# A change to a kernel

A Trainium2 kernel in raw Bass. Each change is traced through the code before it is run; then its result is given, and at the end why.

## The inputs

From the reference program:

~~~python
D_MODEL = 1024
BATCH = 1
SEQ = 256
DEPTH = 1
DA_HEADS = 8
DA_HEAD_DIM = 64
DA_V_DIM = 2 * DA_HEAD_DIM
DA_QK_W = DA_HEADS * 2 * DA_HEAD_DIM
DA_V_W = DA_HEADS * DA_V_DIM
Q_BLOCK = 128
DIL_PAIRS = ((128, 1), (512, 4), (2048, 16))
DIL_HEADS_PER_GROUP = 4
DIL_HEADS = DIL_HEADS_PER_GROUP * len(DIL_PAIRS)
DIL_HEAD_DIM = 64
DIL_W = DIL_HEADS * DIL_HEAD_DIM
DIL_OUT_W = DIL_HEADS_PER_GROUP * DIL_HEAD_DIM
N_BRANCH = 2
IN_COLS = 2 * DA_QK_W + DA_V_W + 3 * DIL_W + N_BRANCH * D_MODEL
ROPE_THETA = 500000.0
ROT_DIM = 16
D_FF = 2816
EPS = 1e-6
NEG = -1e30
N_META = 16
D_HY = 512
HY_GROUPS = 8
HY_SHORT = 3
HY_EMB = 33
HY_BANDS = (HY_EMB - 1) // 2
HY_FFN = 64
HY_TARGET = 1e-2
HY_DECAY_HI = 0.3
HY_DECAY_LO = 1.5
D_RG = 1024
RG_HEADS = 8
RG_HEAD_DIM = D_RG // RG_HEADS
RG_CONV = 4
RG_C = 8.0
PEER_HEADS = 8
N_KEYS = 128
N_EXPERTS = N_KEYS * N_KEYS
D_KEY = 256
D_HALF = D_KEY // 2
PEER_TOPK = 16
PEER_CHUNK = 16
D_IN = 3 * D_HY + 2 * D_RG + 2 * D_MODEL
def setup_inputs(seed=0):
    out = dict(first_inputs(seed))
    for name, value in second_inputs(seed + 1).items():
        if name != "x":
            out[name + "_2"] = value
    return out
def setup_inputs(seed=0):
    import zlib
    import numpy as np
    out = dict(_drawn_inputs(seed))
    spreads = {}
    factors = {'g_final_2': 8.287,
     'g_mix_2': 2.815,
     'b_gate_2': 7.675,
     'hy_conv_b_2': 2.895,
     'hy_b1_2': 2.889,
     'hy_freq_2': 8.0,
     'rg_gate_b_2': 27.47,
     'g_ffn_2': 30.728,
     'rg_conv_b_2': 6.03}
    for name, (base, spread) in spreads.items():
        noise = np.random.default_rng([zlib.crc32(name.encode()), seed]).standard_normal(out[name].shape)
        drawn = base * np.exp(spread * noise) if base else spread * noise
        out[name] = __import__('jax').numpy.asarray(drawn.astype(out[name].dtype))
    for name, factor in factors.items():
        out[name] = (out[name] * factor).astype(out[name].dtype)
    return out
~~~

## The kernel

This version passes the check below. Parts that the changes do not touch are left out, as marked.

~~~python
import math
from contextlib import ExitStack
import numpy as np
import concourse.bass as bass
from concourse import mybir
F32 = mybir.dt.float32
F32R = mybir.dt.float32r
I32 = mybir.dt.int32
U32 = mybir.dt.uint32
ALU = mybir.AluOpType
ACT = mybir.ActivationFunctionType
AX = mybir.AxisListType
P = 128
D = 1024
KT = D // P
T = 256
# ... lines 17 to 21 left out
DA_H = 8
DH = 64
DIL = ((1, 64), (4, 64), (16, 64))
DIL_H = 4
# ... lines 26 to 33 left out
RT = D // P
# ... lines 35 to 42 left out
STAGES = [
    ("ffn1", 3 * FT), ("qk", 28), ("va", KT), ("vd", KT), ("gates", 16), ("proj_b", 2), ("proj_a", 8),
    ("out1", 8), ("ffn2", 3 * FT), ("rgx", 8), ("hyena", 12), ("rggate", 4), ("rgg", 8), ("gl", 16),
    ("hyout", 4), ("rgout", 8), ("out2", 8), ("wq", 16), ("experts", 2 * NK),
]
START, N_CHUNKS = {}, 0
for _name, _n in STAGES:
    START[_name] = N_CHUNKS
    N_CHUNKS += _n
def _split_plan():
    by, hi, lo, before = [], [], [], []
    made = {"hi": 0, "pool": 0, "dve": 0}
    for name, n in STAGES:
        for r in range(n):
            c = START[name] + r
            who = "pool"
            if name in ("proj_b", "rggate", "hyout"):
# ... lines 60 to 95 left out
def build(nc, x_d, meta_d, pos_d, stream_d, cols_d, w1_d, w2_d, w3_d, zt_d, decay_d, dft_d, idft_d, mask_d, sq_d, keys_d, out_d):
    with ExitStack() as ctx:
# ... lines 98 to 123 left out
        oa_parts = over("oa_parts", "arena", 9472, [P, 2, DA_H, T])
        ffn_part = over("ffn_part", "arena", 9472 + 2 * DA_H * T, [P, 2, 2, T])
        merged_parts = over("merged_parts", "arena", 19712, [P, 2, KT, T])
        merged2_parts = over("merged2_parts", "arena", RT * (2 * L + T), [P, 2, KT, T])
        gg_parts = over("gg_parts", "arena", RT * (3 * L + 2 * T), [P, 2, RT, T])
        peer_split = over("peer_split", "aux", 0, [P, NW * CW + 4 * T])
        ps = ctx.enter_context(nc.psum_tensor("ps", [P, 8, 512], F32))
# ... lines 131 to 176 left out
        va, vd = s.take(2, D), s.take(2, 3 * DIL_H * DH)
# ... lines 178 to 180 left out
        da_at, ot = s.take(2, 2 * T), s.take(DA_H, T)
# ... lines 182 to 187 left out
        oa = s.take(DA_H, T)
        s.take(DA_H, T)
        merged = s.take(KT, T)
        s = Space(arena)
        rgx = s.take(RT, L)
        xc = [s.take(RT, L), s.take(RT, T)]
        r_g = [s.take(RT, L), s.take(RT, T)]
        i_g = [s.take(RT, L), s.take(RT, T)]
        m_g = [s.take(RT, L), s.take(RT, T)]
        hu = s.take(12, L)
        gg = s.take(RT, T)
# ... lines 199 to 201 left out
        s = Space(arena, RT * L)
# ... lines 203 to 226 left out
        chunk_done = sem("chunk_done")
# ... lines 228 to 256 left out
        in2_copied, hy_conv, rg_conv, vx_ready = sem("in2_copied"), sem("hy_conv"), sem("rg_conv"), sem("vx_ready")
# ... lines 258 to 276 left out
        def gate_bank(n):
            return ps[:, 4 + n % 2 if n < DA_H else 7 if n == 14 else 6, 0:T]
# ... lines 279 to 302 left out
        def gl_tile(pe, tile, m):
            pe.wait_ge(in2_copied, 5 * RT + RT + m - 1)
            tile(START["gl"] + m, ps[:, 4 + m % 2, 0:T], lambda k: (h_parts[0][:, k, NM:L], h_parts[1][:, k, NM:L])).then_inc(chunk_done, 1)
# ... lines 306 to 323 left out
        def _(pool):
# ... lines 325 to 348 left out
            run(START["rgx"], START["rggate"] - START["rgx"])
            run(START["rgg"], START["hyout"] - START["rgg"])
# ... lines 351 to 365 left out
        def _(act_e):
# ... lines 367 to 371 left out
            A = nc.scalar.activation
# ... lines 373 to 375 left out
            def squares(n, src, w, ready=None):
                if n:
                    act_e.wait_ge(ssq_ready, n)
                for k in range(KT):
                    if ready is not None:
                        act_e.wait_ge(x_ready, ready + k + 1)
                    A(sq[:, k, 0:w], src(k), ACT.Square).then_inc(sq_ready, 1)
            def root(n, w):
                act_e.wait_ge(var_ready, n + 1)
                for p, c in token_tiles(w):
                    ins = A(root_t[0:p, c], root_t[0:p, c], ACT.Sqrt)
                ins.then_inc(std_ready, 1)
            def hi(c, i=0, step=0):
# ... lines 389 to 391 left out
                A(hi_part(c), ring[:, c % NS, :], ACT.Copy).then_inc(hi_ready, 1)
            todo = [0]
            def hi_to(c):
                for n in range(todo[0], c + 1):
                    if BY[n]:
                        hi(n)
                todo[0] = c + 1
            def input_hi(ready, w=T):
                for k in range(KT):
                    act_e.wait_ge(h_ready, ready + k + 1)
                    A(h_parts[0][:, k, L - w:L], h[:, k, L - w:L], ACT.Copy).then_inc(h_hi, 1)
# ... lines 403 to 405 left out
            hi_to(NW - 1)
# ... lines 407 to 417 left out
            A(rope_s, ang, ACT.Sin).then_inc(rope_sin, 1)
            A(rope_c, angq, ACT.Sin).then_inc(rope_sin, 1)
            def ffn(f, base):
                def one(done, buf):
                    act_e.wait_ge(chunk_done, done)
                    A(silu[:, buf, :], ps[:, 4 + buf, 0:T], ACT.Silu).then_inc(silu_ready, 1)
                hi_to(base + 3)
                if f:
                    act_e.wait_ge(act_ready, FT - 1)
                one(base + 2, 0)
                hi_to(base + 5)
                if f:
                    act_e.wait_ge(act_ready, FT)
                one(base + 4, 1)
                with act_e.Fori(0, (FT - 2) // 2) as i:
                    for m in (2, 3):
                        for r in range(3 * m, 3 * m + 3):
                            hi(base + r, i, 6)
                        act_e.wait_ge(act_ready, i * 2 + (f * FT + m - 1))
                        one(i * 6 + (base + 3 * m + 1), m % 2)
                todo[0] = base + 3 * FT
                hi_to(base + 3 * FT + 1)
            ffn(0, START["ffn1"])
            act_e.dma_start(mask, mask_d).then_inc(loaded_mask, 16)
            act_e.wait_ge(chunk_done, START["qk"])
            squares(1, acc, T)
            root(1, T)
            hi_to(START["qk"] + 2)
            squares(2, lambda k: real(x, k), T, 0)
            root(2, T)
            act_e.wait_ge(ssq_ready, 3)
            input_hi(KT)
            def between(n):
                if n == 0:
                    act_e.wait_ge(lam_sum, 1)
                    A(small[:, 4:6], ps[:, 0, 0:2], ACT.Exp).then_inc(lam_exp, 1)
                    act_e.wait_ge(lam_e, 1)
                    A(small[:, 16:32], small[:, 32:48], ACT.Exp, scale=-1.0).then_inc(lam_exp, 1)
                if n in (3, 6):
                    act_e.wait_ge(flt_arg, n // 3)
                    A(hdn[0:FW, :], arg[0:FW, :], ACT.Sin).then_inc(flt_sin, 1)
            for n in range(28):
                act_e.wait_ge(chunk_done, START["qk"] + n + 1)
                if n >= 2:
                    act_e.wait_ge(qk_ready, n - 1)
                A(raw[:, n % 2, :], ps[:, 4 + n % 2, 0:T], ACT.Copy).then_inc(raw_copied, 1)
                hi_to(START["qk"] + n + 3)
                between(n)
            hi_to(START["vd"] + 2)
            act_e.wait_ge(chunk_done, START["vd"])
            for b in range(4):
                A(va[:, b // 2, (b % 2) * 512:(b % 2 + 1) * 512], ps[:, b, :], ACT.Copy).then_inc(v_copied, 1)
            hi_to(START["gates"] + 2)
            def da_exps(hd):
                act_e.wait_ge(da_nbias, hd + 1)
                if hd >= 2:
                    act_e.wait_ge(da_mixed, 2 * (hd - 1))
                for c in range(2):
                    for q in range(2):
                        A(da_p[:, hd % 2, 2 * c + q, :], ps[:, 2 * (hd % 2) + c, q * T:(q + 1) * T], ACT.Exp,
                          bias=small[:, 64 + 8 * (hd % 2) + 2 * c + q:65 + 8 * (hd % 2) + 2 * c + q], scale=DH ** -0.5,
                          accum_out=small[:, 80 + 8 * (hd % 2) + 2 * c + q:81 + 8 * (hd % 2) + 2 * c + q]).then_inc(da_exp, 1)
            def gate_copy(n):
                act_e.wait_ge(chunk_done, START["gates"] + n + 1)
                A(sg[:, n, :], gate_bank(n), ACT.Copy).then_inc(gate_copied, 1)
                hi_to(START["gates"] + n + 3)
            da_exps(0)
            for hd in range(DA_H):
                if hd + 1 < DA_H:
                    da_exps(hd + 1)
                gate_copy(hd)
                act_e.wait_ge(da_turned, hd + 1)
                if hd >= 2:
                    act_e.wait_ge(da_out, hd - 1)
                A(da_at[:, hd % 2, :], ps[:, 6, :], ACT.Copy).then_inc(da_tcopied, 1)
            def dl_exps(j):
                act_e.wait_ge(dl_nbias, j + 1)
                o = 98 + 10 * (j % 2)
                for q in range(2):
                    A(dl_p[j % 2][:, :, q, :], dl_p[j % 2][:, :, q, :], ACT.Exp, bias=small[:, o + 2 + q:o + 3 + q], scale=DH ** -0.5,
                      accum_out=small[:, o + 6 + q:o + 7 + q]).then_inc(dl_exp, 1)
            dl_exps(0)
            gate_copy(DA_H)
# ... lines 501 to 511 stand in the diff
            act_e.wait_ge(sub_var, 1)
            A(sub_root_t, sub_root_t, ACT.Sqrt).then_inc(sub_std, 1)
            for n in range(13, 16):
                gate_copy(n)
            hi_to(START["proj_a"] + 2)
            for hd in range(DA_H):
                act_e.wait_ge(oa_ready, hd + 1)
                A(oa_parts[:, 0, hd, :], oa[:, hd, :], ACT.Copy).then_inc(oa_hi, 1)
            act_e.wait_ge(gate_copied, 2 * KT)
            A(sg[:, :, :], sg[:, :, :], ACT.Sigmoid).then_inc(sg_ready, 1)
            for n in range(KT):
                hi_to(START["proj_a"] + n + 3)
                act_e.wait_ge(merged_ready, n + 1)
                A(merged_parts[:, 0, n, :], merged[:, n, :], ACT.Copy).then_inc(merged_hi, 1)
            hi_to(START["ffn2"] + 1)
            act_e.wait_ge(chunk_done, START["ffn2"])
            squares(3, acc, T)
            hi_to(START["ffn2"] + 2)
            root(3, T)
            squares(4, lambda k: real(x, k), T, 1 * KT)
            root(4, T)
            act_e.wait_ge(ssq_ready, 5)
            input_hi(2 * KT)
            ffn(1, START["ffn2"])
            act_e.wait_ge(chunk_done, START["rgx"])
            squares(5, acc, T)
            hi_to(START["rgx"] + 2)
            root(5, T)
            act_e.wait_ge(loaded_const, 16 * N_CONST)
            squares(6, lambda k: x[:, k, :], L, 2 * KT)
            root(6, L)
            act_e.wait_ge(ssq_ready, 7)
            input_hi(3 * KT, L)
            for n in range(RT):
# ... lines 546 to 552 stand in the diff
                    for t in range(RT):
# ... lines 554 to 561 stand in the diff
            act_e.wait_ge(sp_ready, 2)
            act_e.wait_ge(in2_copied, RT + 4 * RT)
# ... lines 564 to 574 stand in the diff
                for t in range(RT):
                    A(r_g[d][:, t, :], r_g[d][:, t, :], ACT.Exp, scale=small[:, 176 + 8 * d + t:177 + 8 * d + t]).then_inc(decay_ready, 1)
            for n in range(4, RT):
                rgg_gelu(n)
            for d in range(2):
                act_e.wait_ge(rg_den, d + 1)
                A(m_g[d][:, :, :], m_g[d][:, :, :], ACT.Sqrt).then_inc(rg_sqrt, 1)
            for n in range(16):
                act_e.wait_ge(chunk_done, START["gl"] + n + 1)
                A(sgl[:, n, :], ps[:, 4 + n % 2, 0:T], ACT.Sigmoid, bias=col("b_gate_2", n)).then_inc(in2_copied, 1)
                if n < 13:
                    hi_to(START["gl"] + n + 3)
            act_e.wait_ge(rg_ready, 1)
            A(gg_parts[:, 0, :, :], gg[:, :, :], ACT.Copy).then_inc(gg_hi, 1)
            hi_to(START["rgout"] + 2)
            for n in range(KT):
                hi_to(START["rgout"] + n + 3)
                act_e.wait_ge(merged2_ready, n + 1)
                A(merged2_parts[:, 0, n, :], merged2[:, n, :], ACT.Copy).then_inc(merged2_hi, 1)
            hi_to(START["wq"] + 1)
            squares(7, lambda k: real(x, k), T, 3 * KT)
            act_e.dma_start(keys, keys_d).then_inc(loaded_keys, 16)
            root(7, T)
            hi_to(START["wq"] + 2)
            act_e.wait_ge(ssq_ready, 8)
            input_hi(4 * KT)
            def scores_out(g):
                for t in range(2):
                    act_e.wait_ge(sc_out, 2 * g + t + 1)
                    A(sc[:, t, 4 * g:4 * g + 4, :].rearrange("p a b -> p (a b)"), ps[:, 2 * t + g % 2, :], ACT.Copy).then_inc(sc_copied, 1)
            for n in range(16):
                act_e.wait_ge(chunk_done, START["wq"] + n + 1)
                A(pq[:, n, :], ps[:, 4 + n % 2, 0:T], ACT.Copy).then_inc(pq_copied, 1)
                if n and n % 4 == 0:
                    scores_out(n // 4 - 1)
                hi_to(START["wq"] + n + 3)
            scores_out(3)
            base = START["experts"]
            def ahead(e, dst, i=0, step=0):
                n = base + e + 1
                act_e.wait_ge(chunk_done, i * step + n if step else n)
                A(dst, ps[:, 4 + e % 2, 0:T], ACT.Gelu_apprx_tanh).then_inc(gelu_ready, 1)
                if e + NW <= expert_v(0):
                    hi(base + e + NW, i, step)
            hi_to(base + NW - 1)
            with act_e.Fori(0, NA // 6 - 1) as i:
                for m in range(6):
                    ahead(m, gates_all[:, bass.ds(i * 6 + m, 1), :].rearrange("p a t -> p (a t)"), i, 6)
            act_e.wait_ge(cv_ready, 2)
            A(ew[:, 2, :, :], ew[:, 2, :, :], ACT.Exp).then_inc(ce_ready, 1)
            for e in range(NA - 6, NA):
                ahead(e, gates_all[:, e, :])
            def weigh(q, i=0, step=0):
                act_e.wait_ge(ab_raw, i * step + (q + 1) if step else q + 1)
                for m in range(4):
                    t = 4 * q + m
                    g = gt[:, bass.ds(i * (4 * step) + t, 1)] if step else gt[:, t:t + 1]
                    ins = A(sel_a[:, q % 4, m, :], sel_a[:, q % 4, m, :], ACT.Copy, scale=g)
                ins.then_inc(ab_ready, 1)
            def gates_out(q, i=0, step=0):
                act_e.wait_ge(g_token, i * step + (q + 1) if step else q + 1)
                t = bass.ds(i * (4 * step) + 4 * q, 4) if step else slice(4 * q, 4 * q + 4)
                A(gates_all[:, NA:NK, t], ps[:, 4 + q % 4, :].rearrange("p (t e) -> p e t", t=4)[:, NA:NK, :], ACT.Copy).then_inc(g_copied, 1)
            act_e.wait_ge(ewt_ready, 3)
            weigh(0)
            weigh(1)
            with act_e.Fori(0, QUADS // 4 - 1) as i:
                for m in range(4):
                    weigh(m + 2, i, 4)
                    gates_out(m, i, 4)
            for q in range(QUADS - 4, QUADS):
                if q + 2 < QUADS:
                    weigh(q + 2)
                gates_out(q)
            hi(base + expert_v(1))
            hi(base + expert_v(2))
            with act_e.Fori(0, NA // 6) as i:
                for m in range(6):
                    hi(base + NA + NW + m, i, 6)
            def expert(done, buf):
                act_e.wait_ge(chunk_done, done)
                A(ge_p[:, buf, :], ps[:, 4 + buf, 0:T], ACT.Gelu_apprx_tanh).then_inc(gelu_ready, 1)
# ... lines 657 to 669 left out
        def _(dve):
# ... lines 671 to 827 left out
            for hd in range(DA_H):
                if hd + 1 < DA_H:
# ... lines 830 to 833 left out
            dve.wait_ge(da_mixed, 2 * DA_H)
# ... lines 835 to 856 left out
            da_take(DA_H - 1)
            dl_max(1)
            dl_probs(0)
            for j in range(DIL_H):
                if j + 1 < DIL_H:
                    dl_probs(j + 1)
                dl_take(j)
                if j + 2 < DIL_H:
# ... lines 865 to 867 left out
            V.tensor_scalar(sub_root_t, ps[:, 0, 0:2 * DA_H], f / P, f * EPS, ALU.mult, ALU.add).then_inc(sub_var, 1)
            dve.wait_ge(sub_std, 1)
            V.reciprocal(sub_rstd_t, sub_root_t).then_inc(sub_rstd, 1)
            for hd in range(DA_H):
                dve.wait_ge(sub_spread, hd // 2 + 1)
                V.scalar_tensor_tensor(oa[:, hd, :], ot[:, hd, :], col("g_subln"), acc(hd), ALU.mult, ALU.mult).then_inc(oa_ready, 1)
            for hd in range(DA_H):
# ... lines 875 to 896 left out
            for n in range(RT):
                dve.wait_ge(in2_copied, n + 1)
                for d in range(2):
                    w = [col("rg_conv_w_2", (4 * d + j) * RT + n) for j in range(4)]
                    dst = xc[d][:, n, :]
                    src = rgx[:, n, :] if d == 0 else rgx[:, n, NM:L]
                    link(V.tensor_scalar(dst, src, w[0], col("rg_conv_b_2", d * RT + n), ALU.mult, ALU.add))
# ... lines 904 to 922 left out
            for d in range(2):
                dve.wait_ge(rg_tanh, RT * (d + 1))
# ... lines 925 to 929 left out
            dve.wait_ge(decay_ready, 2 * RT)
            for d in range(2):
# ... lines 932 to 936 left out
                for t in range(RT):
# ... lines 938 to 942 left out
            dve.wait_ge(in2_copied, RT + 4 * RT + RT)
            V.tensor_tensor(gg[:, :, :], gg[:, :, :], m_g[1][:, :, :], ALU.mult).then_inc(rg_ready, 1)
# ... lines 945 to 959 left out
            V.tensor_tensor(gg_parts[:, 1, :, :], gg[:, :, :], gg_parts[:, 0, :, :].bitcast(F32), ALU.subtract).then_inc(gg_lo, 1)
            dve.wait_ge(in2_copied, RT + 4 * RT + RT + 16)
# ... lines 962 to 1091 left out
        def _(pe):
# ... lines 1093 to 1107 left out
            def tile(c, out, parts, ready=None):
                low(c)
                for k in range(KT):
                    if ready:
                        pe.wait_ge(ready[0], ready[1] + k + 1)
                    ins = product(out, c, k * P, parts(k), k == 0, k == KT - 1)
                return ins
            def h_real(k):
# ... lines 1116 to 1135 left out
            def ffn(f, base):
                def first(j, buf, i=0, step=0):
                    for half in range(2):
                        c = ffn_up(base, j) - 1 + half
                        low(c, i, step)
                        for k in range(KT):
                            if j == 0 and half == 0:
                                pe.wait_ge(h_lo, f * 2 * KT + k + 1)
                            ins = product(ps[:, 4 + buf, half * T:(half + 1) * T], c, k * P, h_real(k), k == 0, k == KT - 1)
# ... lines 1145 to 1190 left out
                    ins.then_inc(flt_pe, 1)
                if n in (17, 20, 23):
                    m = (n - 17) // 3
                    f0, fn = LT[m]
                    pe.wait_ge(flt_k, 6 + 2 * m)
                    for d, src in ((0, ksum), (1, kdif)):
                        for k, (t0, tn) in enumerate(LT):
                            ins = M(ps[0:fn, 1 + d, :], dft[0:tn, k, d, f0:f0 + fn], src[0:tn, k, :], start=(k == 0), stop=(k == 2))
                    ins.then_inc(flt_pe, 1)
            pe.wait_ge(lam_prod, 2)
            M(ps[:, 0, 0:2], ones, small[:, 0:2], start=True, stop=True).then_inc(lam_sum, 1)
            for n in range(28):
                if n >= 2:
                    pe.wait_ge(raw_copied, n - 1)
                tile(START["qk"] + n, ps[:, 4 + n % 2, 0:T], h_real, (h_lo, KT) if n == 0 else None).then_inc(chunk_done, 1)
                if n:
                    swap_tile(n - 1)
                between(n)
            swap_tile(27)
            pe.wait_ge(flt_k, 12)
            pe.wait_ge(lam_exp, 1)
            for name, width, b0 in (("va", D, 0), ("vd", 3 * DIL_H * DH, 4)):
                if b0:
                    pe.wait_ge(qk_ready, 28)
                for k in range(KT):
                    c = START[name] + k
                    low(c)
                    for t in range(2):
                        tokens = slice(NM + t * P, NM + (t + 1) * P)
                        for n in range(2):
                            w = min(512, width - 512 * n)
                            for m, (a, b) in enumerate(((0, hi_part(c)), (0, ring_lo[:, c % NS, :]), (1, hi_part(c)))):
                                ins = M(ps[:, b0 + 2 * t + n, 0:w], h_parts[a][:, k, tokens], b[:, n * 512:n * 512 + w], start=(k == 0 and m == 0), stop=(k == KT - 1 and m == 2))
                    ins.then_inc(chunk_done, 1)
            pe.wait_ge(v_copied, 8)
            def da_score(hd):
                if hd >= 2:
                    pe.wait_ge(da_exp, 4 * (hd - 1))
                for c in range(2):
                    r0 = DH * c
                    for q in range(2):
                        ins = M(ps[:, 2 * (hd % 2) + c, q * T:(q + 1) * T], qk[r0:r0 + DH, hd, q * P:(q + 1) * P], qk[r0:r0 + DH, 8 + hd, :], start=True, stop=True)
                ins.then_inc(da_scores, 1)
            def gate_tile(n):
                if n >= 2:
                    pe.wait_ge(gate_copied, n - 1 if n < DA_H or n >= 14 else n)
                tile(START["gates"] + n, gate_bank(n), h_real).then_inc(chunk_done, 1)
            def da_values(hd):
                pe.wait_ge(da_tcopied, hd + 1)
                if hd:
                    pe.wait_ge(ot_ready, hd)
                for kt in range(2):
                    ins = M(ps[:, 7, 0:T], va[:, kt, hd * P:(hd + 1) * P], da_at[:, hd % 2, kt * T:(kt + 1) * T], start=(kt == 0), stop=(kt == 1))
                ins.then_inc(da_out, 1)
            da_score(0)
            for hd in range(DA_H):
                if hd + 1 < DA_H:
                    da_score(hd + 1)
                gate_tile(hd)
                if hd:
                    da_values(hd - 1)
                pe.wait_ge(da_mixed, 2 * (hd + 1))
                for kt in range(2):
                    for q in range(2):
                        ins = nc.tensor.transpose(ps[:, 6, kt * T + q * P:kt * T + (q + 1) * P], da_a[:, hd % 2, q, kt * P:(kt + 1) * P], ident)
                ins.then_inc(da_turned, 1)
            def dl_score(j):
                r0 = DH * (j % 2)
                if j:
                    pe.wait_ge(dl_nbias, j)
                for g in range(3):
                    n = (DIL_H * g + j) // 2
                    for q in range(2):
                        ins = M(ps[:, g, q * T:(q + 1) * T], qk[r0:r0 + DH, 16 + n, q * P:(q + 1) * P], qk[r0:r0 + DH, 22 + n, :], start=True, stop=True)
                ins.then_inc(dl_scores, 1)
            dl_score(0)
            da_values(DA_H - 1)
            gate_tile(DA_H)
            pe.wait_ge(ot_ready, DA_H)
            for j in range(DIL_H):
# ... lines 1271 to 1283 stand in the diff
                for n in range(6):
                    g, kt = n // 2, n % 2
                    at = (DIL_H * g + j) * DH
                    ins = M(ps[r0:r0 + DH, 7, 0:T], vd[:, kt, at:at + DH], dl_pt[:, g, kt, :], start=(n == 0), stop=(n == 5))
                ins.then_inc(dl_out, 1)
            for hd in range(DA_H):
                pe.wait_ge(sub_sq, hd + 1)
                for t in range(2):
                    c = 2 * hd + t
                    ins = M(ps[:, 0, c:c + 1], merged[:, hd, t * P:(t + 1) * P], ones[:, 0:1], start=True, stop=True)
            ins.then_inc(sub_sum, 1)
            gate_tile(13)
            pe.wait_ge(sub_rstd, 1)
            for hd in range(DA_H):
                for t in range(2):
                    c = 2 * hd + t
                    ins = spread(acc(hd)[:, t * P:(t + 1) * P], sub_rstd_t[:, c:c + 1], P)
                if hd % 2:
                    ins.then_inc(sub_spread, 1)
            pe.wait_ge(od_ready, DIL_H)
            gate_tile(14)
            gate_tile(15)
            pe.wait_ge(od_ready, DIL_H)
            pe.wait_ge(oa_ready, DA_H)
            for n in range(KT):
                c = START["proj_b"] + n // 4
                ins = tile_whole(c, acc(n), lambda k: odt[:, k, :], 2, (n % 4) * 2 * P)
                if n % 4 == 3:
                    ins.then_inc(chunk_done, 1)
            for n in range(KT):
                if n >= 2:
                    pe.wait_ge(merged_ready, n - 1)
                tile(START["proj_a"] + n, ps[:, 4 + n % 2, 0:T], lambda k: (oa_parts[:, 0, k, :], oa_parts[:, 1, k, :]), (oa_lo, 0) if n == 0 else None).then_inc(chunk_done, 1)
            pe.wait_ge(merged_ready, KT)
            for n in range(KT):
                tile(START["out1"] + n, acc(n), lambda k: (merged_parts[:, 0, k, :], merged_parts[:, 1, k, :]), (merged_lo, 0) if n == 0 else None).then_inc(chunk_done, 1)
            sums(3, T)
            sums(4, T)
            ffn(1, START["ffn2"])
            sums(5, T)
            sums(6, L)
            for n in range(RT):
                if n >= 2:
                    pe.wait_ge(in2_copied, n - 1)
                tile(START["rgx"] + n, ps[:, 4 + n % 2, 0:L], h_all, (h_lo, 3 * KT) if n == 0 else None).then_inc(chunk_done, 1)
            pe.wait_ge(in2_copied, RT)
            for n in range(12):
                if n >= 6:
                    pe.wait_ge(hy_conv, n - 5)
                tile(START["hyena"] + n, hyena_bank(n)[:, 0:L], h_all).then_inc(chunk_done, 1)
            pe.wait_ge(rg_conv, RT)
            pe.wait_ge(var_ready, 7)
            for d in range(2):
                w = L if d == 0 else T
                for g in range(2):
                    c = START["rggate"] + 2 * d + g
                    land(c)
                    for t in range(RT):
                        n = (2 * d + g) * RT + t
                        if n >= 2:
                            pe.wait_ge(in2_copied, RT + n - 1)
                        M(ps[:, 6 + n % 2, 0:w], ring[:, c % NS, t * P:(t + 1) * P], xc[d][:, t, :], start=True, stop=True).then_inc(rg_gated, 1)
                    pe.wait_ge(rg_gated, (2 * d + g + 1) * RT)
                    pe.sem_inc(chunk_done, 1)
            pe.wait_ge(vx_ready, HYT)
            for n, (t0, tn) in enumerate(LT):
                for c in range(HYT):
                    ins = nc.tensor.transpose(ps[0:tn, n, c * P:(c + 1) * P], hu[:, c, t0:t0 + tn], ident)
# ... lines 1352 to 1360 stand in the diff
                    pe.wait_ge(ys_ready, 2 * n)
                for d in range(2):
# ... lines 1363 to 1374 stand in the diff
                    pe.wait_ge(hy_ready, c - 1)
                for n, (f0, fn) in enumerate(LT):
                    for d in range(2):
                        ins = M(ps[:, 2 + c % 2, 0:T], ys[0:fn, n, d, c * P:(c + 1) * P], idft[0:fn, n, d, :], start=(n == 0 and d == 0), stop=(n == 2 and d == 1))
                ins.then_inc(conv_out, 1)
            pe.wait_ge(hy_ready, HYT)
            for n in range(KT):
                ins = tile_whole(START["hyout"] + n // 2, acc(n), lambda k: hu[:, 4 + k, 0:T], 4, (n % 2) * 4 * P)
                if n % 2:
                    ins.then_inc(chunk_done, 1)
            pe.wait_ge(gg_lo, 1)
            pe.wait_ge(in2_copied, 6 * RT + 16)
            for n in range(KT):
                if n >= 2:
                    pe.wait_ge(merged2_ready, n - 1)
                tile(START["rgout"] + n, ps[:, 4 + n % 2, 0:T], lambda k: (gg_parts[:, 0, k, :], gg_parts[:, 1, k, :])).then_inc(chunk_done, 1)
            pe.wait_ge(merged2_ready, KT)
            for n in range(KT):
                if n >= 2:
                    pe.wait_ge(x_ready, 24 + n - 1)
                tile(START["out2"] + n, ps[:, 4 + n % 2, 0:T], lambda k: (merged2_parts[:, 0, k, :], merged2_parts[:, 1, k, :]), (merged2_lo, 0) if n == 0 else None).then_inc(chunk_done, 1)
            sums(7, T)
            pe.wait_ge(x_ready, 32)
            def key_scores(n):
                g = n // 4
                pe.wait_ge(pq_copied, n + 1)
                if n == 0:
                    pe.wait_ge(loaded_keys, 16)
                if n % 4 == 0 and g >= 2:
                    pe.wait_ge(sc_copied, 2 * (g - 1))
                for t in range(2):
                    ins = M(ps[:, 2 * t + g % 2, (n % 4) * P:(n % 4 + 1) * P], pq[:, n, t * P:(t + 1) * P], keys[:, n, :], start=True, stop=True)
                    if n % 4 == 3:
                        ins.then_inc(sc_out, 1)
            for n in range(16):
                if n >= 2:
                    pe.wait_ge(pq_copied, n - 1)
                tile(START["wq"] + n, ps[:, 4 + n % 2, 0:T], h_real, (h_lo, 4 * KT) if n == 0 else None).then_inc(chunk_done, 1)
                if n:
                    key_scores(n - 1)
            key_scores(15)
            base = START["experts"]
            def first(e, i=0, step=0):
                c = base + expert_u(e)
                low(c, i, step)
                for k in range(KT):
                    ins = product(ps[:, 4 + e % 2, 0:T], c, k * P, h_real(k), k == 0, k == KT - 1)
                ins.then_inc(chunk_done, 1)
            def second(e, begin=False, end=False, i=0, step=0):
                c = base + expert_v(e)
                low(c, i, step)
                pe.wait_ge(peer_act, later(e + 1, i, step))
                for t in range(KT):
                    ins = product(acc(t), c, t * P, (peer_part[0][:, e % 2, :], peer_part[1][:, e % 2, :]), begin and t % 2 == 0, end)
                ins.then_inc(chunk_done, 1)
            first(0)
            first(1)
            with pe.Fori(0, NA // 6 - 1) as i:
                for m in range(2, 8):
                    pe.wait_ge(gelu_ready, i * 6 + (m - 1))
                    first(m, i, 6)
            for e in range(NA - 4, NA):
                pe.wait_ge(gelu_ready, e - 1)
                first(e)
            pe.wait_ge(ew_ready, 1)
            for n in range(3):
                for t in range(2):
                    ins = nc.tensor.transpose(ps[:, 1 + n, t * P:(t + 1) * P], ew[:, n, t, :], ident)
                ins.then_inc(ew_turned, 1)
            pe.wait_ge(gelu_ready, NA)
            def four(q, i=0, step=0):
                pe.wait_ge(ab_ready, i * step + (q + 1) if step else q + 1)
                for m in range(4):
                    ins = M(ps[:, 4 + q % 4, m * P:(m + 1) * P], sel_b[:, q % 4, m, :], sel_a[:, q % 4, m, :], start=True, stop=True)
                ins.then_inc(g_token, 1)
            for q in range(4):
                four(q)
            with pe.Fori(0, QUADS // 4 - 1) as i:
                for m in range(4, 8):
                    pe.wait_ge(g_gated, i * 4 + (m - 3))
# ... lines 1455 to 1582 left out
~~~

## The check

Each version is built for the chip and then run in the instruction-level simulator with its race detector on. The run must end, and the outputs must be finite and agree with the reference within bounds. A version can fail by a data race, a semaphore race, a deadlock, NaN or inf, wrong values, a read of memory that it has not written, or a refusal by the build. The simulator fills memory that was never written with NaN and refuses most reads of bytes that still belong to an earlier tile.

## Change 1, to the kernel above

~~~diff
--- before.py
+++ after.py
@@ -501,11 +501,14 @@
             for j in range(DIL_H):
                 if j + 1 < DIL_H:
                     dl_exps(j + 1)
+                if j == 0:
+                    gate_copy(DA_H + 1)
                 act_e.wait_ge(dl_turned, j + 1)
                 if j >= 1:
                     act_e.wait_ge(dl_out, j)
                 A(dl_pt[:, :, :, :].rearrange("p a b c -> p a (b c)"), ps[:, 3:6, :], ACT.Copy).then_inc(dl_tcopied, 1)
-                gate_copy(DA_H + 1 + j)
+                if j + 1 < DIL_H:
+                    gate_copy(DA_H + 2 + j)
             for hd in range(DA_H):
                 act_e.wait_ge(ot_ready, hd + 1)
                 A(merged[:, hd, :], ot[:, hd, :], ACT.Square).then_inc(sub_sq, 1)
@@ -546,7 +549,6 @@
                 act_e.wait_ge(chunk_done, START["rgx"] + n + 1)
                 A(rgx[:, n, :], ps[:, 4 + n % 2, 0:L], ACT.Copy).then_inc(in2_copied, 1)
                 hi_to(START["rgx"] + n + 3)
-            hi_to(START["rgg"] + 1)
             for d in range(2):
                 w = L if d == 0 else T
                 for g, buf in ((0, r_g), (1, i_g)):
@@ -554,8 +556,8 @@
                         n = (2 * d + g) * RT + t
                         act_e.wait_ge(rg_gated, n + 1)
                         A(buf[d][:, t, :], ps[:, 6 + n % 2, 0:w], ACT.Sigmoid, bias=col("rg_gate_b_2", n)).then_inc(in2_copied, 1)
-                    if d == 0 and g == 0:
-                        hi_to(START["rgg"] + 2)
+                    if g == 0:
+                        hi_to(START["rgg"] + 1 + d)
             for n in range(3):
                 act_e.wait_ge(vt_turned, n + 1)
                 A(vt(n)[0:LT[n][1], :], ps[0:LT[n][1], n, :], ACT.Copy).then_inc(vt_ready, 1)
@@ -564,11 +566,13 @@
             for d in range(2):
                 for t in range(RT):
                     A(m_g[d][:, t, :], r_g[d][:, t, :], ACT.Tanh, scale=small[:, 160 + 8 * d + t:161 + 8 * d + t]).then_inc(rg_tanh, 1)
+                hi_to(START["rgg"] + 3 + d)
             act_e.wait_ge(rg_tanh, 2 * RT)
             def rgg_gelu(n):
                 act_e.wait_ge(chunk_done, START["rgg"] + n + 1)
-                A(gg[:, n, :], ps[:, 4 + n % 2, 0:T], ACT.Gelu_apprx_tanh).then_inc(in2_copied, 1)
-                hi_to(START["rgg"] + n + 3)
+                A(gg[:, n, :], ps[:, 4 + n % 4, 0:T], ACT.Gelu_apprx_tanh).then_inc(in2_copied, 1)
+                if n >= 2:
+                    hi_to(START["rgg"] + n + 3)
             for d in range(2):
                 rgg_gelu(2 * d)
                 rgg_gelu(2 * d + 1)
@@ -1271,13 +1275,16 @@
                 r0 = DH * (j % 2)
                 if j + 1 < DIL_H:
                     dl_score(j + 1)
+                if j == 0:
+                    gate_tile(DA_H + 1)
                 pe.wait_ge(dl_prob, 2 * (j + 1))
                 for g in range(3):
                     for kt in range(2):
                         for q in range(2):
                             ins = nc.tensor.transpose(ps[:, 3 + g, kt * T + q * P:kt * T + (q + 1) * P], dl_p[j % 2][:, g, q, kt * P:(kt + 1) * P], ident)
                 ins.then_inc(dl_turned, 1)
-                gate_tile(DA_H + 1 + j)
+                if j + 1 < DIL_H:
+                    gate_tile(DA_H + 2 + j)
                 pe.wait_ge(dl_tcopied, j + 1)
                 if j:
                     pe.wait_ge(od_ready, j)
@@ -1352,9 +1359,9 @@
                 ins.then_inc(vt_turned, 1)
             pe.wait_ge(in2_copied, 5 * RT)
             for n in range(RT):
-                if n >= 2:
-                    pe.wait_ge(in2_copied, 5 * RT + n - 1)
-                tile(START["rgg"] + n, ps[:, 4 + n % 2, 0:T], h_real).then_inc(chunk_done, 1)
+                if n >= 4:
+                    pe.wait_ge(in2_copied, 5 * RT + n - 3)
+                tile(START["rgg"] + n, ps[:, 4 + n % 4, 0:T], h_real).then_inc(chunk_done, 1)
             pe.wait_ge(vt_ready, 3)
             for n, (f0, fn) in enumerate(LT):
                 if n:
@@ -1363,12 +1370,8 @@
                     for m, (t0, tn) in enumerate(LT):
                         ins = M(ps[0:fn, d, :], dft[0:tn, m, d, f0:f0 + fn], vt(m)[0:tn, :], start=(m == 0), stop=(m == 2))
                 ins.then_inc(spec_ready, 1)
-                if n == 0:
-                    for m in range(8):
-                        gl_tile(pe, tile, m)
-                else:
-                    for m in range(8 + 4 * (n - 1), 8 + 4 * n):
-                        gl_tile(pe, tile, m)
+                for m in (range(10), range(10, 13), range(13, 16))[n]:
+                    gl_tile(pe, tile, m)
             pe.wait_ge(ys_ready, 6)
             for c in range(HYT):
                 if c >= 2:
~~~

### Trace

1. Hunks in order.
 - ACT dilated loop: `gate_copy(9)` moves ahead of the `dl_turned` wait at j=0, and copies 10, 11, 12 follow at j=0, 1, 2. Touches sg, bank 6, gate_copied, hi_to.
 - ACT after the rgx loop: `hi_to(START["rgg"] + 1)` is removed.
 - ACT sigmoids: `if d == 0 and g == 0: hi_to(rgg+2)` becomes `if g == 0: hi_to(rgg+1+d)`.
 - ACT tanh loop: `hi_to(rgg+3+d)` is added. `rgg_gelu` reads bank 4+n%4 and calls hi_to only for n>=2.
 - PE dilated loop: `gate_tile(9)` moves to j=0 before the `dl_prob` wait; tiles 10, 11, 12 follow at j=0, 1, 2.
 - PE rgg: banks 4+n%4, wait on in2_copied loosened to 5*RT+n-3 for n>=4.
 - PE gl: tiles are split 10/3/3 over the three spectra instead of 8/4/4.

2. Gate tiles, numbers. PE order was 8; 9, 10, 11, 12 at j=0..3; 13. It is now 8; 9 and 10 at j=0; 11 at j=1; 12 at j=2; none at j=3; 13. ACT copies in the same order: 8; 9, 10 at j=0; 11; 12; none; then 13 to 15. The index sets agree, so chunk_done keeps its sequence.

3. Can bank 6 be overwritten early? `gate_bank` gives 6 for n=8..13 and 15. `gate_tile(9)` waits gate_copied >= 9, i.e. copy 8. Tile 10 waits for 10, tile 12 for 12, tile 13 for 13. The dilated work uses banks 0-2 (scores), 3-5 (turns) and 7 (values), so bank 6 has only the gates, and each tile follows the completed copy before it.

4. Does the new order lock? PE reaches `gate_tile(9)` after dl_score(1). Copy 8 on ACT needs dl_exps(0), hence dl_nbias 1, which PE's dl_score(1) also needed. Copy 9 on ACT comes after dl_exps(1), needing dl_nbias 2. On DVE `dl_max(1)` precedes `dl_probs(0)`, and the scores it needs come from dl_score(1), already issued. Tile 10 then waits for copy 9, which ACT makes before it waits for dl_turned. Tile 11 waits for copy 10, which follows dl_tcopied 1 on ACT. At j=3 PE and ACT both skip.

 Weights: copy n issues hi_to(gates+n+3), so tile 9 has its high part from copy 6, and tile 13 from copy 10. No cycle.

5. The removed `hi_to(START["rgg"] + 1)`. What did it supply? `hi_to(c)` walks `for n in range(todo[0], c + 1): if BY[n]: hi(n)`, so it makes every split chunk not yet made up to c, not only the two rgg ones. From STAGES: rgx is 8 chunks at offset 0..7 from START["rgx"], hyena 12 at 8..19, rggate 4 at 20..23, rgg at 24.

 The preceding ACT loop runs n=0..7 with hi_to(rgx+n+3). First trip reaches rgx+3, a middle trip n=4 reaches rgx+7, last trip n=7 reaches rgx+10. That is hyena 0, 1 and 2. In the old text the next line went through rgx+25, so it made hyena 3..11 (offsets 11..19), and then rgg 0 and 1.

6. Does another printed ACT call make offsets 11..19 before they are needed? After the loop the next statement is `for d in range(2)`, then for each t `act_e.wait_ge(rg_gated, n + 1)` with n=0. The next hi_to is `hi_to(START["rgg"] + 1 + d)`, reached only after all eight waits of d=0, g=0, i.e. rg_gated 8. No hi_to stands between.

7. Who raises rg_gated? Only PE's rggate matmuls, `...start=True, stop=True).then_inc(rg_gated, 1)`. In PE's program they follow `for n in range(12): ... tile(START["hyena"] + n, ...)` and `pe.wait_ge(rg_conv, RT)`. PE is one in-order instruction stream, and a wait that is not met holds what follows.

8. Do hyena tiles need the high part? `tile` calls `low(c)` and then `product(out, c, ...)`, the same as rgx, qk and the gates. The whole-ring path is a different one: proj_b and hyout go through `tile_whole`, rggate through `land(c)` and the raw `ring`. The split plan's exception names only `("proj_b", "rggate", "hyout")`, so hyena keeps who="pool". Pool's `run(START["rgx"], START["rggate"] - START["rgx"])` covers 20 chunks, rgx plus hyena, which matches a split hyena. The hi write is `A(hi_part(c), ring...).then_inc(hi_ready, 1)` on ACT.

 The bodies of `low`, `product` and Pool's run are left out. The low part is what remains of a chunk after its high part, as the printed gg_parts and its subtract show for activations, and hi_ready is the signal that the high part exists.

9. Follow it by hand. PE: rgx 0..7, in2_copied 8 met, hyena 0, 1, 2 run on offsets 8, 9, 10. Hyena 3 is offset 11: its high part was never issued, so `low` cannot be satisfied. PE holds there; its wait on hy_conv starts only at n=6. ACT finished rgx copy 7, hi(rgx+10), and now stands at rg_gated >= 1, with zero increments made. PE can issue an increment only after hyena 3..11; ACT can issue hi(rgx+11) only after rg_gated reaches 8. That is a cycle, independent of timing. Pool would also stand, lacking hi_ready for offset 11.

10. Could it escape if `low` did not wait for that chunk? Then the passing version would have an unordered read of hi_part against ACT's write, which the race detector would refuse. So a wait exists.

11. Remaining places, briefly. rgg in banks 4..7: banks 6 and 7 held the rggate products, and PE waits in2_copied 5*RT = 40, which is 8 rgx copies plus 32 sigmoids. Tile 4 reuses bank 4 and waits 41 (gelu 0); tile 7 waits 44 (gelu 3). gl tile 0 uses bank 4 and waits 47, gelu 6, past gelu 4 which read bank 4; tile 1 waits 48, past gelu 5 on bank 5. These are ordered.

12. rgg high parts: +0 and +1 after d=0, g=0, +2 after d=1, g=0, +3 and +4 with the tanhs, +5 at gelu 2, +10 (gl 2) at gelu 7. Tile 5 needs +5, which needs gelu 2 and so tile 2 only. The gl split 10/3/3 sums to 16, and tiles up to 9 need only gelu and sigmoid progress from ACT; how DVE's left-out lines order rg_den against the spectra is not printed. None of this is reached.

13. Weighing: the gate moves and bank rotation hold up. The removed hi_to carried hyena chunks 3..11 besides the two rgg ones, and the replacement sits behind rg_gated, which needs those chunks. The stall is certain on every schedule and comes before the rgg and gl changes. The forecast is a deadlock between ACT and PE at hyena tile 3, the only doubt being the left-out body of `low`.

Verdict before the run: it deadlocks (chance of passing: 4 in 100).

### Result

The version deadlocked.

~~~text
DeadlockException: Deadlock detected!
simulate(): machine quiescent with 61 timeline(s) still parked — deadlock:
  core 0 I-11498: parked on SemWait { wait: SyncWait { sync_type: semaphore, id: 106, ant_name: Some("chunk_done"), wait_mode: sem_ge_reg, wait_value: None, wait_reg: Some("SP_tmp_79") }, receive_overhead_ns: 0 }
  core 0 I-1543: parked on SemWait { wait: SyncWait { sync_type: semaphore, id: 189, ant_name: Some("rg_gated"), wait_mode: sem_ge_imm, wait_value: Some(1), wait_reg: None }, receive_overhead_ns: 8 }
  core 0 I-3666: parked on SemWait { wait: SyncWait { sync_type: semaphore, id: 106, ant_name: Some("chunk_done"), wait_mode: sem_ge_imm, wait_value: Some(222), wait_reg: None }, receive_overhead_ns: 7 }
[cut]
~~~

## Trying a fix

Steps 5 to 9 found this fault: the parked `rg_gated` 1 is ACT's first sigmoid wait. By STAGES the parked `chunk_done` 222 is hyena tile 3 finishing (hyena starts at 218); its waiter is unnamed and the message is cut. Hyena's high parts must precede the sigmoids; rgg's may stay late.

~~~diff
--- before.py
+++ after.py
@@ -550,4 +550,5 @@
                 A(rgx[:, n, :], ps[:, 4 + n % 2, 0:L], ACT.Copy).then_inc(in2_copied, 1)
                 hi_to(START["rgx"] + n + 3)
+            hi_to(START["rggate"] - 1)
             for d in range(2):
                 w = L if d == 0 else T
~~~

ACT again makes the high parts of hyena 3 to 11 before its first `rg_gated` wait, so PE can reach the rggate products, while rgg 0 and 1 stay behind the sigmoids as the change wants. No semaphore count moves. The rotated rgg banks and the 10/3/3 gl split now run for the first time; a low part or a DVE wait in left-out lines could tie gl 8 or 9 to the second spectrum. That risk is moderate. Chance of passing: 83 in 100.

The patched version passed the check.

The run bears out the cause, and the patch cures the fault: the simulator reached the end with correct values, though the patched version was not run on a chip. It gives up no part of the change, since rgg's high parts stay behind at least the first eight sigmoids. The start of hyena at 218 rests on FT = 22, a left-out line. The gl split, the bank rotation and the gate moves passed together; no run tested one alone.

## Why change 1 failed

A call of `hi_to(c)` makes every split chunk still pending up to c, not the last one alone. That rule comes from the printed loop `for n in range(todo[0], c + 1)`. Before the change, the deleted call stood ahead of ACT's first sigmoid wait, and so supplied the rest of hyena in passing.

A chip would likely hang too (not run): the hang page of the Trainium skill lists unsatisfiable semaphore waits as a cause.

The trace in hindsight. The forecast was right. Steps 5 to 7 decided it, and they hold.

Steps 8 to 10 rest partly on left-out lines: the rest of the split plan and the bodies of `low`, `product` and Pool's run. The stop, together with the cure by one added `hi_to`, settles that hyena tile 3 needs its high part; that tiles 4 to 11 need theirs follows from the same call of `tile` and the left-out split plan, and was not tested one by one. That Pool also stood is likely, not shown.

The gate moves, four-bank rotation and 10/3/3 split remain in the patched version, which passed. That settles step 12's doubt for the simulator.

To carry over. When a catch-up call such as `hi_to(c)` is deleted or moved later, list every index between the previous call's end and its own, and check that no consumer of these stands before the signal that a wait now ahead of the next call needs.
